# A change to a kernel

A Trainium2 kernel in Tile. Each change is traced through the code before it is run; then its result is given, and at the end why.

## The inputs

From the reference program:

~~~python
D_MODEL = 1024
BATCH = 1
SEQ = 256
DEPTH = 2
N_MIXERS = 4
ALPHA = (2 * DEPTH) ** 0.25
BETA = (8 * DEPTH) ** -0.25
LN_EPS = 1e-5
ML_HEADS = 4
ML_DV = D_MODEL // ML_HEADS
ML_DK = ML_DV // 2
ML_CHUNK = 64
ML_IN = 2 * ML_HEADS * ML_DK + 2 * D_MODEL + 4 * ML_HEADS
GLA_HEADS = 4
GLA_DK = D_MODEL // 2 // GLA_HEADS
GLA_DV = D_MODEL // GLA_HEADS
GLA_RANK = 16
GLA_TAU = 16.0
GLA_CHUNK = 32
GLA_IN = 2 * GLA_HEADS * GLA_DK + 2 * D_MODEL + 2 * GLA_RANK
LRU_WIDTH = D_MODEL
LRU_BLOCKS = 4
LRU_BW = LRU_WIDTH // LRU_BLOCKS
CONV_WIDTH = 4
LRU_C = 8.0
LRU_IN = 2 * LRU_WIDTH
MLA_HEADS = 8
MLA_NOPE = 128
MLA_ROPE = 64
MLA_DV = 128
MLA_Q_RANK = 384
MLA_KV_RANK = 256
MLA_IN = MLA_Q_RANK + MLA_KV_RANK + MLA_ROPE
ROPE_THETA = 10000.0
Q_BLOCK = 128
N_EXPERTS = 16
EXPERT_FF = 1024
CAPACITY_FACTOR = 2
N_MLSTM = (DEPTH - 0 + N_MIXERS - 1) // N_MIXERS
N_GLA = (DEPTH - 1 + N_MIXERS - 1) // N_MIXERS
N_LRU = (DEPTH - 2 + N_MIXERS - 1) // N_MIXERS
HEAD_DIM = 64
def setup_inputs(seed=0):
    out = dict(first_inputs(seed))
    for name, value in second_inputs(seed + 1).items():
        if name != "x":
            out[name + "_2"] = value
    for name, value in third_inputs(seed + 2).items():
        if name != "x":
            out[name + "_3"] = value
    return out
def setup_inputs(seed=0):
    import zlib
    import numpy as np
    out = dict(_drawn_inputs(seed))
    spreads = {}
    factors = {'mlstm_norm_g': 3.41,
     'gla_norm_g': 3.893,
     'l0_norm_g_2': 4.005,
     'l0_nsa_gate_b_2': 5.298,
     'l0_cmp_pe_k_2': 8.0,
     'mem_norm_g_2': 8.0,
     'pool_scale_3': 2.822,
     'c_w_in_3': 5.794,
     'c_w_out_3': 5.714,
     'rel_bias_3': 8.0,
     'final_norm_3': 2.789}
    for name, (base, spread) in spreads.items():
        noise = np.random.default_rng([zlib.crc32(name.encode()), seed]).standard_normal(out[name].shape)
        drawn = base * np.exp(spread * noise) if base else spread * noise
        out[name] = jnp.asarray(drawn.astype(out[name].dtype))
    for name, factor in factors.items():
        out[name] = (out[name] * factor).astype(out[name].dtype)
    return out
~~~

## The kernel

This version passes the check below. Parts that the changes do not touch are left out, as marked.

~~~python
import math
from contextlib import ExitStack
import numpy as np
import concourse.bass as bass
import concourse.tile as tile
from concourse import mybir
from concourse._compat import with_exitstack
import concourse._compat as _compat
def _quiet(msg, *args, **kwargs):
    kwargs.pop("level", None)
_compat.warn_once_per_call_stack = _quiet
_compat.log.warn_once_per_call_stack = _quiet
# ... lines 13 to 21 left out
OP = mybir.AluOpType
AX = mybir.AxisListType
PSUM = bass.MemoryType.PSUM
D = 1024
T = 256
P = 128
NT = 2
ALPHA = 4.0 ** 0.25
NEG = -1.0e30
def _consts():
# ... lines 32 to 48 left out
    wl = np.zeros((P, 2, 6, 2, 64), np.float32)
    pm = np.zeros((P, 7, P), np.float32)
    u, x = i[:, None], i[None, :]
    for l in range(7):
# ... lines 53 to 55 left out
        if l < 6:
            wl[:, 0, l, 0] = ((u >= m) & (u <= x))[:, odd]
            wl[:, 0, l, 1] = ((u > x) & (u < m))[:, ~odd]
            wl[:, 1, l, 0] = ((u >= x) & (u < m))[:, ~odd]
            wl[:, 1, l, 1] = ((u >= m) & (u < x))[:, odd]
        pm[:, l] = (u // (2 * w) == x // (2 * w)) & (u // w != x // w)
    c["c_gla"] = wl.reshape(P, 2, 6, P)
# ... lines 63 to 95 left out
class Net:
    def __init__(self, ctx, tc, a):
# ... lines 98 to 106 left out
        self.ps = pool("ps", 8, space=PSUM)
# ... lines 108 to 111 left out
        self.ident = self.const.tile([P, P], F32, name="ident")
        nc.scalar.dma_start(self.ident, a["c_ident"])
# ... lines 114 to 116 left out
        nc.vector.tensor_copy(self.identb, self.ident)
# ... lines 118 to 124 left out
    def plan(self, *jobs):
        for w, kt, c0, n in jobs:
            nk = max(d for d in range(1, kt + 1) if kt % d == 0 and d * n <= 2048)
            m = max(d for d in range(1, nk + 1) if nk % d == 0 and d * n <= 1024)
            for r0 in range(0, kt, nk):
# ... lines 130 to 135 left out
    def ahead(self):
        nc = self.nc
        while self.done < min(self.use + LOOK, self.limit):
# ... lines 139 to 144 left out
            h = self.split_p.tile([P, 1024], F32R, tag="wh", name="wh")
            l = self.split_p.tile([P, 1024], F32R, tag="wl", name="wl")
# ... lines 147 to 152 left out
    def piece(self, n):
        self.ahead()
        m, h, l, n_ = self.ready.pop(self.use)
        assert n_ == n, (n_, n)
        self.use += 1
        self.ahead()
        return m, h, l
    def back(self, *gens):
        self.bg.extend(gens)
    def pump(self, n=1):
        for _ in range(n):
            while self.bg:
                try:
                    next(self.bg[0])
                    break
                except StopIteration:
                    self.bg.pop(0)
    def drain(self):
        while self.bg:
            self.pump()
    def bank(self, shape, dt=F32):
        return self.ps.tile(shape, dt, tag="ps", name="ps")
    def dense(self, xT, kt, n, evac):
        nc = self.nc
        xh, xl = xT
        ps = [self.bank([P, 512])[:, :n] for _ in range(NT)]
        k0 = 0
        while k0 < kt:
            m, wh, wl = self.piece(n)
            for k in range(m):
                kk = k0 + k
                for t in range(NT):
                    s = slice(t * P, (t + 1) * P)
                    nc.tensor.matmul(ps[t], xh[:, kk, s], wh[:, k], start=kk == 0, stop=False)
                    nc.tensor.matmul(ps[t], xh[:, kk, s], wl[:, k], start=False, stop=False)
                    nc.tensor.matmul(ps[t], xl[:, kk, s], wh[:, k], start=False, stop=kk == kt - 1)
            k0 += m
            if k0 == kt:
                for t in range(NT):
                    evac(t, ps[t])
            yield
    def dense_T(self, xT, kt, n, evac):
        nc = self.nc
        xh, xl = xT
        nt = n // P
        ps = [self.bank([P, 2, T]) for _ in range(0, nt, 2)]
        k0 = 0
        while k0 < kt:
            m, wh, wl = self.piece(n)
            for k in range(m):
                kk = k0 + k
                for j in range(nt):
                    o, s = ps[j // 2][:, j % 2], slice(j * P, (j + 1) * P)
                    kw = dict(skip_group_check=True)
                    nc.tensor.matmul(o, wh[:, k, s], xh[:, kk], start=kk == 0 and j % 2 == 0, stop=False, **kw)
                    nc.tensor.matmul(o, wh[:, k, s], xl[:, kk], start=False, stop=False, **kw)
                    nc.tensor.matmul(o, wl[:, k, s], xh[:, kk], start=False, stop=kk == kt - 1, **kw)
            k0 += m
            if k0 == kt:
# ... lines 212 to 217 stand in the diff
        nc = self.nc
        yh, yl = yT
        j = 0
        while j < nk:
            m, wh, wl = self.piece(D)
            for k in range(m):
                first, last = o["k"] == 0, o["k"] == o["kt"] - 1
                for t in range(NT):
                    s = slice(t * P, (t + 1) * P)
                    for c in range(2):
                        cs = slice(c * 512, (c + 1) * 512)
                        for wt, y, f, l in ((wh, yh, first, False), (wl, yh, False, False), (wh, yl, False, last)):
                            nc.tensor.matmul(o["ps"][t][c], y[:, j + k, s], wt[:, k, cs], start=f, stop=l)
                o["k"] += 1
            j += m
            yield
    def out_end(self, o, xs, ys):
        nc, x = self.nc, self.x
        for c in range(2):
            for t in range(NT):
                s = slice(c * 512, (c + 1) * 512)
                if ys == 1.0:
                    nc.vector.scalar_tensor_tensor(x[:, t, s], x[:, t, s], xs, o["ps"][t][c], op0=OP.mult, op1=OP.add)
                else:
                    nc.vector.scalar_tensor_tensor(x[:, t, s], o["ps"][t][c], ys, x[:, t, s], op0=OP.mult, op1=OP.add)
    def bcast(self, ap, n, tag="bc"):
        t = self.bc.tile([P, n], F32, tag=tag, name=tag)
        self.nc.gpsimd.dma_start(t, bass.AP(tensor=ap.tensor, offset=ap.offset, ap=[[0, P], [1, n]]))
        return t
    def rsqrt(self, v, shape, eps, scale=1.0, pool=None):
        nc = self.nc
        pool = pool or self.sm
        s, y, q = (pool.tile(shape, F32, tag=f"rs_{n}", name=f"rs_{n}") for n in "syq")
        nc.vector.tensor_scalar(s, v, scale, eps, op0=OP.mult, op1=OP.add)
        yi, si = y.bitcast(I32), s.bitcast(I32)
        nc.vector.tensor_scalar(yi, si, 1, None, op0=OP.logical_shift_right)
        nc.vector.tensor_scalar(yi, yi, -1, 1597463007, op0=OP.mult, op1=OP.add)
        for _ in range(3):
            nc.vector.tensor_tensor(q, y, y, op=OP.mult)
            nc.vector.scalar_tensor_tensor(q, q, -0.5, s, op0=OP.mult, op1=OP.mult)
            nc.vector.scalar_tensor_tensor(y, q, 1.5, y, op0=OP.add, op1=OP.mult)
        return y
    def xT_tiles(self):
        return tuple(self.xtp.tile([P, 8, T], F32R, tag=t, name=t) for t in ("xTh", "xTl"))
    def yT_tiles(self, pool, kt, bufs=2):
        return tuple(pool.tile([P, kt, T], F32R, tag=t, name=t, bufs=bufs) for t in ("yTh", "yTl"))
    def to_T(self, src, w, dst, gain=None):
        nc = self.nc
        h, l = dst
        for j in range(0, w // P, 2):
            pt = self.bank([P, 2, T])
            for i in range(2):
                for t in range(NT):
                    nc.tensor.transpose(pt[:, i, t * P:(t + 1) * P], src[:, t, (j + i) * P:(j + i + 1) * P], self.ident)
            if gain is None:
                nc.scalar.activation(h[:, j:j + 2], pt, AF.Copy)
                nc.vector.tensor_tensor(l[:, j:j + 2], pt, h[:, j:j + 2], op=OP.subtract)
            else:
                for i in range(2):
                    g = gain[:, j + i:j + i + 1]
                    nc.scalar.activation(h[:, j + i], pt[:, i], AF.Copy, scale=g)
                    nc.vector.scalar_tensor_tensor(l[:, j + i], pt[:, i], g, h[:, j + i], op0=OP.mult, op1=OP.subtract)
    def stats(self, xs, c, out_mv):
        nc = self.nc
        st = self.sm.tile([P, 2, 6], F32, tag="st6", name="st6")
        w = xs.shape[-1] // c
        for i in range(c):
            nc.vector.bn_stats(st[:, i], xs[:, i * w:(i + 1) * w])
        nc.vector.bn_aggr(out_mv, st[:, :c])
    def layer_norm(self, g, b):
        nc, x = self.nc, self.x
        for t in range(NT):
            mv = self.sm.tile([P, 2], F32, tag="ln_mv", name="ln_mv")
            self.stats(x[:, t], 2, mv)
            r = self.rsqrt(mv[:, 1:], [P, 1], 1e-5)
            nmr = self.sm.tile([P, 1], F32, tag="ln_nmr", name="ln_nmr")
            nc.vector.scalar_tensor_tensor(nmr, mv[:, :1], -1.0, r, op0=OP.mult, op1=OP.mult)
            for c in range(2):
                s = slice(c * 512, (c + 1) * 512)
                nc.scalar.activation(x[:, t, s], x[:, t, s], AF.Identity, bias=nmr, scale=r)
                nc.vector.tensor_tensor(x[:, t, s], x[:, t, s], g[:, s], op=OP.mult)
                nc.vector.tensor_tensor(x[:, t, s], x[:, t, s], b[:, s], op=OP.add)
    def log_sigmoid(self, out, f, e):
        nc = self.nc
        nc.scalar.activation(e, f, AF.Abs)
        nc.scalar.activation(e, e, AF.Exp, scale=-1.0)
        nc.scalar.activation(e, e, AF.Ln, bias=1.0)
        nc.vector.scalar_tensor_tensor(out, f, 0.0, e, op0=OP.min, op1=OP.subtract)
    def mlstm_plan(self):
        w, wo = self.a["mlstm_w_in"][0], self.a["mlstm_w_out"][0]
        self.plan((w, 8, 3072, 16), *((w, 8, c, 512) for c in (512, 0, 1024, 1536, 2048, 2560)), (wo, 8, 0, D),
                  (self.a["moe_router"][0], 8, 0, 16))
    def mlstm(self):
        nc, a, x = self.nc, self.a, self.x
        H, DK, DV = 4, 128, 256
        tri = self.tri
        with self.tc.tile_pool(name="ml", bufs=1) as po, self.tc.tile_pool(name="ml2", bufs=2) as p2:
            sel = po.tile([4, 4, P], F32, name="sel")
            nc.scalar.dma_start(sel, a["c_sel"])
            gb = po.tile([P, 16], F32, name="gb")
            ap = a["mlstm_gate_b"]
            nc.scalar.dma_start(gb, bass.AP(tensor=ap.tensor, offset=ap.offset, ap=[[0, P], [1, 16]]))
            ng = self.bcast(a["mlstm_norm_g"], D)
# ... lines 321 to 328 stand in the diff
            sg = po.tile([P, NT, D], F32, name="sg")
            def ev_v(c):
                return lambda t, ps: nc.scalar.activation(v[:, t, c * 512:(c + 1) * 512], ps, AF.Copy)
            def ev_o(c):
                s = slice(c * 512, (c + 1) * 512)
                def ev(t, ps):
# ... lines 335 to 346 stand in the diff
            self.pump(1)
            pb = self.bank([P, NT, 2, H])
            for d in range(2):
                for t in range(NT):
                    far = t == 1 - d
                    nc.tensor.matmul(pb[:, t, d], tri[:, d], lf[:, t, d], start=True, stop=not far)
                    if far:
                        nc.tensor.matmul(pb[:, t, d], tri[:, 2], lf[:, 1 - t, d], start=False, stop=True)
            nc.vector.tensor_copy(B, pb)
            av = po.tile([P, NT, 2, H], F32, name="av")
            nc.vector.tensor_tensor(av, gt[:, :, :, 0, :], B, op=OP.subtract)
            self.pump(1)
            pa = self.bank([4, 2, T])
            for d in range(2):
                for t in range(NT):
                    nc.tensor.transpose(pa[:, d, t * P:(t + 1) * P], av[:, t, d], self.ident)
            mm = [po.tile([4, 2, 384], F32, name=f"mm{i}") for i in range(2)]
            for i in range(2):
                nc.gpsimd.memset(mm[i], 0.0)
            nc.vector.tensor_scalar(mm[0][:, 0, 128:], pa[:, 0], 0.0, None, op0=OP.max)
            nc.vector.tensor_scalar(mm[0][:, 1, :256], pa[:, 1], 0.0, None, op0=OP.max)
            for i in range(8):
                s, o, n = mm[i % 2], mm[1 - i % 2], 1 << i
                nc.vector.tensor_tensor(o[:, 0, 128:], s[:, 0, 128:], s[:, 0, 128 - n:384 - n], op=OP.max)
                nc.vector.tensor_tensor(o[:, 1, :256], s[:, 1, :256], s[:, 1, n:256 + n], op=OP.max)
                if i % 3 == 2:
                    self.pump(1)
            M = [mm[0][:, 0, 128:], mm[0][:, 1, :256]]
            self.pump(2)
            pm = self.bank([P, NT, 2, H])
            for d in range(2):
                for t in range(NT):
                    nc.tensor.transpose(pm[:, t, d], M[d][:, t * P:(t + 1) * P], self.ident[:4, :4])
            lim = po.tile([P, NT, 2, H], F32, name="lim")
            nc.vector.tensor_tensor(lim, pm, B, op=OP.add)
            nc.scalar.activation(lim, lim, AF.Exp, scale=-1.0)
            self.pump(1)
            W = [po.tile([P, 2, 384], F32, name=f"W{h}") for h in range(H)]
            for h in range(H):
                pe = [self.bank([P, 384]) for _ in range(2)]
                for t in range(NT):
                    o, r = (pe[0][:, :256], M[0]) if t == 0 else (pe[0][:, 256:], M[0][:, 128:])
                    nc.tensor.matmul(o, sel[:, h], r, start=True, stop=False)
                    nc.tensor.matmul(o[:, :P], self.identb, self.negb[:, 0], start=False, stop=True)
                for t in range(NT):
                    o, r = (pe[1][:, :128], M[1][:, :128]) if t == 0 else (pe[1][:, 128:], M[1])
                    nc.tensor.matmul(o, sel[:, h], r, start=True, stop=False)
                    nc.tensor.matmul(o[:, -P:], self.identb, self.negb[:, 1], start=False, stop=True)
                E = p2.tile([P, 2, 384], F32, tag="E", name="E")
                nc.scalar.activation(E[:, 0, :256], pe[0][:, :256], AF.Exp, bias=av[:, 0, 0, h:h + 1])
                nc.scalar.activation(E[:, 0, 256:], pe[0][:, 256:], AF.Exp, bias=av[:, 1, 0, h:h + 1])
                nc.scalar.activation(E[:, 1, :128], pe[1][:, :128], AF.Exp, bias=av[:, 0, 1, h:h + 1])
                nc.scalar.activation(E[:, 1, 128:], pe[1][:, 128:], AF.Exp, bias=av[:, 1, 1, h:h + 1])
                pS = self.bank([P, NT, T])
                for t in range(NT):
                    nc.tensor.matmul(pS[:, t], kT[:, h, t * P:(t + 1) * P], qT[:, h], start=True, stop=True)
# ... lines 403 to 409 left out
            for h in range(H):
# ... lines 411 to 421 left out
                            nc.tensor.matmul(pd[:, t, d:d + 1], wt, tri[:, 2, :1], start=i == 0, stop=i == len(pp) - 1)
                rd = p2.tile([P, NT, 2], F32, tag="rd", name="rd")
                nc.scalar.activation(rd, pd, AF.Abs)
                nc.vector.tensor_tensor(rd, rd, lim[:, :, :, h], op=OP.max)
                nc.vector.reciprocal(rd, rd)
                for t in range(NT):
                    hs = hh[:, t, h * DV:(h + 1) * DV]
                    nc.scalar.activation(hs, pn[t][:, 0], AF.Copy, scale=rd[:, t, :1])
                    nc.vector.scalar_tensor_tensor(hs, pn[t][:, 1], rd[:, t, 1:], hs, op0=OP.mult, op1=OP.add)
                    self.stats(hs, 1, mv[:, t, h])
                self.pump(2)
            self.drain()
            self.heads_out(po, hh, mv, sg, H, DV)
            self.layer_norm(*self.ln_gb(0, 0))
    def ln_gb(self, i, j):
        return self.bcast(self.a["ln_g"][i, j], D), self.bcast(self.a["ln_b"][i, j], D)
    def heads_out(self, po, hh, mv, sg, H, DV):
        nc = self.nc
        r = self.rsqrt(mv[:, :, :, 1], [P, NT, H], 1e-5)
        op = self.out_begin(8)
        full = self.xT_tiles()
        for h in range(H + 1):
            if h < H:
                s = slice(h * DV, (h + 1) * DV)
                for t in range(NT):
                    nc.vector.tensor_scalar(hh[:, t, s], hh[:, t, s], mv[:, t, h, :1], r[:, t, h:h + 1],
                                            op0=OP.subtract, op1=OP.mult)
                    nc.vector.tensor_tensor(hh[:, t, s], hh[:, t, s], sg[:, t, s], op=OP.mult)
                yT = tuple(q[:, 2 * h:2 * h + 2] for q in full)
                self.to_T(hh[:, :, s], DV, yT)
                self.back(self.out_feed(op, yT, 2))
            if h:
                self.pump(2)
        self.drain()
        self.out_end(op, ALPHA, 1.0)
    def gla_plan(self):
        w, wo = self.a["gla_w_in"][0], self.a["gla_w_out"][0]
        self.plan((w, 8, 3072, 32), *((w, 8, c, 512) for c in (512, 0, 1024, 1536, 2048, 2560)), (wo, 8, 0, D),
                  (self.a["moe_router"][1], 8, 0, 16))
    def gla(self):
        nc, a, x = self.nc, self.a, self.x
        H, DK, DV = 4, 128, 256
        with self.tc.tile_pool(name="gl", bufs=1) as po, self.tc.tile_pool(name="gl2", bufs=2) as p2:
            wl = po.tile([P, 2, 6, P], F32R, name="wl")
            nc.gpsimd.dma_start(wl, a["c_gla"])
            wt = po.tile([P, 6, P], F32R, name="wt")
            nc.gpsimd.dma_start(wt, a["c_glatop"])
            pair = po.tile([P, 7, P], mybir.dt.uint8, name="pair")
            nc.gpsimd.dma_start(pair, a["c_pair"])
            sg = po.tile([P, NT, D], F32, name="sg")
            gw = sg[:32, 0].rearrange("p (d n) -> p d n", d=2)
            nc.gpsimd.memset(gw, 0.0)
            nc.gpsimd.dma_start(gw[:16, 0], a["gla_gate_w"][0, 0])
            nc.gpsimd.dma_start(gw[16:, 1], a["gla_gate_w"][0, 1])
            gb = self.bcast(a["gla_gate_b"], 1024)
# ... lines 477 to 483 stand in the diff
            def ev_v(c):
                return lambda t, ps: nc.scalar.activation(v[:, t, c * 512:(c + 1) * 512], ps, AF.Copy)
            def ev_o(c):
                s = slice(c * 512, (c + 1) * 512)
                def ev(t, ps):
# ... lines 489 to 506 stand in the diff
            for t in range(NT):
                for d in range(2):
                    pl = self.bank([P, 512])
                    nc.tensor.matmul(pl, glT[:, t * P:(t + 1) * P], gw[:, d], start=True, stop=True)
                    nc.vector.tensor_tensor(f[:, t, d], pl, gb[:, d * 512:(d + 1) * 512], op=OP.add)
            nc.scalar.activation(e, f, AF.Abs)
            nc.scalar.activation(e, e, AF.Exp, scale=-1.0)
            self.pump(1)
            nc.scalar.activation(e, e, AF.Ln, bias=1.0)
            self.pump(1)
            for t in range(NT):
                nc.vector.scalar_tensor_tensor(f[:, t], f[:, t], 0.0, e[:, t], op0=OP.min, op1=OP.subtract)
                nc.scalar.activation(la[0][:, t], f[:, t], AF.Copy)
                nc.vector.tensor_tensor(la[1][:, t], f[:, t], la[0][:, t], op=OP.subtract)
                self.pump(2)
            hx = po.tile([P, NT, D], F32, tag="hx", name="hx")
            mv = po.tile([P, NT, H, 2], F32, name="mv")
            def decays(h, t):
                qk = p2.tile([P, 16, P], F32, tag="qk", name="qk")
                hs = slice(h * DK, (h + 1) * DK)
                kw = dict(skip_group_check=True)
                for b in range(4):
                    px = self.bank([P, 4, P])
                    flat = px.rearrange("p a b -> p (a b)")
                    first = True
                    if b < 3:
                        for l in (2 * b, 2 * b + 1):
                            w = 64 >> l
                            for d in range(2):
                                off = (l % 2) * 256 + (w if d == 0 else 0)
                                step = 128 - w if d == 0 else 128 + w
                                o = bass.AP(tensor=flat.tensor, offset=flat.offset + off,
                                            ap=[flat.ap[0], [step, 2], [2 * w, 64 // w], [1, w]])
                                for s in la:
                                    nc.tensor.matmul(o, s[:, t, d, hs], wl[:, d, l], start=first, stop=s is la[1], **kw)
                                    first = False
                    else:
                        dq, dk, iq, ik = ((1, 0, 0, 1), (0, 1, 2, 3))[t]
                        for j, d, i in ((0, 0, 4), (0, 1, 5), (1, dq, iq), (2, dk, ik)):
                            for s in la:
                                nc.tensor.matmul(px[:, j], s[:, t, d, hs], wt[:, i], start=first, stop=s is la[1], **kw)
                                first = False
                    n = 4 if b < 3 else 3
                    nc.scalar.activation(qk[:, 4 * b:4 * b + n], px[:, :n], AF.Exp, scale=1.0 / 16)
                q_, k_ = qT[:, h, t * P:(t + 1) * P], kT[:, h, t * P:(t + 1) * P]
                mul = lambda eng, o, y, n: eng.tensor_tensor(o, o, y[:, None, :].to_broadcast([P, n, P]), op=OP.mult)
                mul(nc.vector, qk[:, 0:12:2], q_, 6)
                mul(nc.gpsimd, qk[:, 1:12:2], k_, 6)
                mul(nc.vector, qk[:, 12:14], q_, 2)
                mul(nc.gpsimd, qk[:, 14:15], k_, 1)
                return qk
            def scores(h, t, qk, S):
                s = slice(t * P, (t + 1) * P)
                p0, p1 = self.bank([P, 4, P]), self.bank([P, 4, P])
                nc.tensor.matmul(p1[:, 3], kT[:, h, s], qT[:, h, s], start=True, stop=True)
# ... lines 562 to 599 left out
    def moe(self, i, mem=False):
        nc, a, x = self.nc, self.a, self.x
        E, CAP, EX = 16, 32, 3
        with self.tc.tile_pool(name="moe", bufs=1) as po, self.tc.tile_pool(name="moex", bufs=EX) as px, \
# ... lines 604 to 608 left out
            steps = [(g, name, k0, nk) for g in range(4) for name in ("moe_w_gate", "moe_w_up", "moe_w_down")
                     for k0, nk in ((0, 2), (2, 2), (4, 2), (6, 1), (7, 1))]
            count = [0]
            def load(g, name, k0, nk):
                out = []
                for e in range(4):
# ... lines 615 to 619 left out
                    else:
                        tag = "wh" if k0 == 6 else "wl"
                        r = self.split_p.tile([P, 1024], F32, tag=tag, name=tag)
                    rv = r.rearrange("p (k n) -> p k n", k=nk)
                    nc.sync.dma_start(rv, a[name][i, 4 * g + e].rearrange("(p k) n -> p k n", k=8)[:, k0:k0 + nk])
# ... lines 625 to 634 left out
            for _ in self.dense(xT, 8, E, ev_r):
# ... lines 636 to 640 left out
            for t in range(NT):
                nc.tensor.transpose(pa[:, t * P:(t + 1) * P], aff[:, t], self.ident)
            at = [po.tile([E, T], F32, name=f"at{j}") for j in range(3)]
            nc.vector.tensor_copy(at[0], pa)
            xh, xl = self.xT_tiles()
            for t in range(NT):
                xv = x[:, t].rearrange("p (m k) -> p k m", k=8)
                h_, l_ = (q[:, 4 * t:4 * t + 4].rearrange("p a (b m) -> p (a b) m", m=P) for q in (xh, xl))
# ... lines 649 to 660 left out
            for t in range(NT):
                nc.tensor.transpose(pm[:, t], mT[:, t * P:(t + 1) * P], self.ident[:E, :E])
# ... lines 663 to 672 left out
            for t in range(NT):
                nc.vector.tensor_tensor(Pm[:, t], slot[:, t, :, None].to_broadcast([P, E, CAP]),
                                        slots[:, None, :].to_broadcast([P, E, CAP]), op=OP.is_equal)
            xin = po.tile([P, 8, E * CAP], F32, name="xin")
            for k in range(8):
                pg = self.bank([P, 512])
                j = 0
                for t in range(NT):
                    for s in (xh, xl):
                        xs = s[:, 4 * t + k // 2, (k % 2) * P:(k % 2 + 1) * P]
                        nc.tensor.matmul(pg, xs, Pm[:, t].rearrange("p e c -> p (e c)"), start=j == 0, stop=j == 3)
                        j += 1
                if k % 2:
                    nc.vector.tensor_copy(xin[:, k], pg)
                else:
                    nc.scalar.activation(xin[:, k], pg, AF.Copy)
# ... lines 689 to 691 left out
            def late():
                for g in range(0, 4, 2):
                    pt = self.bank([P, 2, T])
                    for gg in range(2):
                        for t in range(NT):
                            nc.tensor.transpose(pt[:, gg, t * P:(t + 1) * P], Pf[:, t, g + gg], self.ident)
# ... lines 698 to 704 left out
                nc.vector.tensor_reduce(gv, gvt, axis=AX.X, op=OP.add)
# ... lines 706 to 711 left out
            def expert_mm(lhs):
                ps = [self.bank([P, 512]) for _ in range(2)]
                for _ in range(5):
                    g, name, k0, nk = next(it)
                    ws = load(g, name, k0, nk)
                    if g:
                        self.pump(1)
                    for k in range(nk):
                        for c in range(2):
                            for e in range(4):
                                kk = k0 + k
                                nc.tensor.matmul(ps[c][32 * e:32 * e + 32], lhs(kk, e), ws[e][:, k, c * 512:(c + 1) * 512],
                                                 start=kk == 0, stop=kk == 7, tile_position=(0, 32 * e))
                return ps
            for g in range(4):
                hsb = p2.tile([P, 1024], F32, tag="hsb", name="hsb", bufs=1)
                lhs_in = lambda k, e: xin[:, k, (4 * g + e) * 32:(4 * g + e + 1) * 32]
                pg = expert_mm(lhs_in)
                for c in range(2):
                    nc.scalar.activation(hsb[:, c * 512:(c + 1) * 512], pg[c], AF.Silu)
# ... lines 732 to 737 left out
                for k in range(0, 8, 4):
                    pt = self.bank([P, 4, P])
                    for kk in range(4):
                        nc.tensor.transpose(pt[:, kk], hv[:, k + kk], self.ident)
# ... lines 742 to 760 left out
            for t in range(NT):
                for c in range(2):
                    s = slice(c * 512, (c + 1) * 512)
                    nc.vector.scalar_tensor_tensor(x[:, t, s], x[:, t, s], ALPHA, py[t][c], op0=OP.mult, op1=OP.add)
# ... lines 765 to 767 left out
    def sin_cos(self, p, ang, shape, name):
# ... lines 769 to 773 left out
        for nm, shift in (("cos", 0.25), ("sin", 0.0)):
            k = p.tile(shape, F32, tag="sc_k", name="sc_k")
            o = self.const.tile(shape, F32, name=f"{name}_{nm}")
            nc.vector.tensor_scalar(k, ang, 1.0 / two_pi, shift, op0=OP.mult, op1=OP.add)
            nc.vector.tensor_scalar(k, k, 12582912.0, None, op0=OP.add)
            nc.vector.tensor_scalar(k, k, -12582912.0, None, op0=OP.add)
            nc.vector.scalar_tensor_tensor(o, k, -c1, ang, op0=OP.mult, op1=OP.add)
            nc.vector.scalar_tensor_tensor(o, k, -c2, o, op0=OP.mult, op1=OP.add)
            nc.vector.scalar_tensor_tensor(o, k, -c3, o, op0=OP.mult, op1=OP.add)
            if shift:
                nc.vector.tensor_scalar(o, o, math.pi / 2, None, op0=OP.add)
# ... lines 785 to 794 left out
    def rstd(self, src, p, scale=1.0):
# ... lines 796 to 799 left out
        nc.vector.tensor_tensor(ss, s2[:, :, 0], s2[:, :, 1], op=OP.add)
# ... lines 801 to 803 left out
    def prep(self):
        nc, a = self.nc, self.a
        with self.tc.tile_pool(name="prep", bufs=1) as p:
# ... lines 807 to 819 left out
            nc.tensor.transpose(pt, rows, self.ident[:80, :80])
# ... lines 821 to 849 left out
    def mem(self):
# ... lines 851 to 859 left out
        for i in range(2):
# ... lines 861 to 863 left out
            self.back(self.dense_T(mT, 8, 256, lambda j, ps, k=k: nc.scalar.activation(k[:, j:j + 2], ps, AF.Copy)),
                      self.dense(mT, 8, 256, lambda t, ps, v=v: nc.vector.tensor_copy(v[:, t], ps)))
    def pre(self, i, p):
        xT = self.xT_tiles()
        self.to_T(self.x, D, xT, gain=self.gains[:, i])
        return xT, self.rstd(self.x, p)
    def spread(self, r, p):
# ... lines 871 to 873 left out
        for t in range(NT):
            nc.vector.tensor_scalar(dg[:, t], self.ident, r[:, t:t + 1], None, op0=OP.mult)
# ... lines 876 to 879 left out
    def later(self, fn):
        fn()
        yield
# ... lines 883 to 885 left out
    def attend(self, p2, n, q_of, k_of, v_of, done, causal=True, mask=None, bias=None):
# ... lines 887 to 898 left out
        def scores(i):
# ... lines 900 to 904 left out
            if mask is not None:
                nc.tensor.matmul(ps, self.identb, mask(t)[:, None, :].to_broadcast([P, m, wd]), start=False, stop=True, **kw)
            elif causal:
                nc.tensor.matmul(ps[:, :, wd - P:], self.identb, self.negb[:, 1][:, None, :].to_broadcast([P, m, P]),
# ... lines 909 to 912 left out
            for j, h in enumerate(hs):
                o, src, sc = pr[:, j * wd:(j + 1) * wd], ps[:, j], 1.0
                if bias is not None:
                    nc.vector.tensor_tensor_reduce(out=o, in0=ps[:, j], in1=bias(h, t, wd), scale=-1.0, scalar=3.0e38,
                                                   op0=OP.add, op1=OP.min, accum_out=mx[t][:, h:h + 1])
# ... lines 918 to 920 left out
        def turn(i):
# ... lines 922 to 925 left out
            for j in range(nb):
                nc.tensor.transpose(pt[:, j], pr[:, j * P:(j + 1) * P], self.ident)
# ... lines 928 to 942 left out
        for i in range(len(groups) + 2):
# ... lines 944 to 947 left out
            yield
# ... lines 949 to 955 left out
    def even(self):
        nc, a = self.nc, self.a
        with self.tc.tile_pool(name="ev", bufs=1) as po, self.tc.tile_pool(name="ev2", bufs=2) as p2:
            gb = po.tile([P, 24], F32, name="gb")
            ap = a["l0_nsa_gate_b_2"]
            nc.gpsimd.dma_start(gb, bass.AP(tensor=ap.tensor, offset=ap.offset, ap=[[0, P], [1, 24]]))
# ... lines 962 to 982 left out
            def rot(dst, ps, t, nh):
# ... lines 984 to 986 left out
                cb = cos[:, t][:, None, None, :].to_broadcast([P, nh, 2, 32])
                sb = sin[:, t][:, None, :].to_broadcast([P, nh, 32])
# ... lines 989 to 992 left out
                nc.gpsimd.tensor_tensor(o[:, :, 1], o[:, :, 1], tm[:, :, 1], op=OP.add)
            def turned(o, src, scale=1.0):
                nt = o.shape[1]
                for j in range(0, nt, 2):
                    pt = self.bank([P, 2, T])
                    for i in range(2):
                        for t in range(NT):
                            nc.tensor.transpose(pt[:, i, t * P:(t + 1) * P], src(t, j + i), self.ident)
                    nc.scalar.activation(o[:, j:j + 2], pt, AF.Copy, scale=scale)
            def rotated():
                tmp = p2.tile([P, NT, 512], F32, tag="rq", name="rq")
                return tmp, self.dense(xT, 8, 512, lambda t, ps: rot(tmp[:, t], ps, t, 8))
# ... lines 1005 to 1021 left out
            def ev2(t, ps):
                dup(1, t, ps[:, :128])
                nc.scalar.activation(nvw[:, t], ps[:, 128:256], AF.Copy, scale=r[:, t:t + 1])
                nc.vector.scalar_tensor_tensor(gates[:, t], ps[:, 256:280], r[:, t:t + 1], gb, op0=OP.mult, op1=OP.add)
# ... lines 1026 to 1034 left out
            self.back(self.dense(xT, 8, 512, ev1), g_nq, self.dense(xT, 8, 280, ev2))
# ... lines 1036 to 1039 left out
            for j, nm in enumerate("kv"):
                nc.tensor.transpose(pp[:, j], pe[nm].rearrange("l g d -> l (g d)"), self.ident[:32, :32])
# ... lines 1042 to 1065 left out
            nc.vector.tensor_scalar(gates, gates, 1.0, None, op0=OP.add)
# ... lines 1067 to 1074 left out
            self.back(g_mq, g_mk, turn_later(mqT, mq_, 0.125),
                      self.dense(xT, 8, 512, lambda t, ps: nc.scalar.activation(mv[:, t], ps, AF.Copy, scale=r[:, t:t + 1])),
                      turn_later(mkT, mk_), self.dense(xT, 8, 512, ev_e),
                      self.dense(xT, 8, 512, ev_z(0, 512)), self.dense(xT, 8, 512, ev_z(512, 512)))
# ... lines 1079 to 1087 left out
            nc.vector.tensor_copy(hv, hid[1][:, None, :].to_broadcast([P, 4, 16]))
# ... lines 1089 to 1095 left out
            nc.vector.tensor_tensor(vcb, bd[:, :, None].to_broadcast([P, 8, 64]), pv[:, None, :].to_broadcast([P, 8, 64]), op=OP.mult)
# ... lines 1097 to 1099 left out
            def compressed():
# ... lines 1101 to 1106 left out
                cb = lambda j, n=8: cm[:, j][:, :, None, :].to_broadcast([P, NT, n, 16])
                for i in range(2):
                    nc.vector.tensor_tensor(sc[:, :, i::2], cb(0, 4), ps[i], op=OP.add)
                mx = po.tile([P, NT, 8], F32, name="cmx")
                nc.vector.tensor_reduce(mx, sc, axis=AX.X, op=OP.max)
                nc.vector.tensor_tensor(sc, sc, mx[:, :, :, None].to_broadcast([P, NT, 8, 16]), op=OP.subtract)
                nc.scalar.activation(sc, sc, AF.Exp)
                nc.vector.tensor_tensor(sc, sc, cb(1), op=OP.mult)
                nc.vector.tensor_reduce(mx, sc, axis=AX.X, op=OP.add)
# ... lines 1116 to 1118 left out
                yield
                pt = self.bank([P, NT, P])
                for t in range(NT):
                    nc.tensor.transpose(pt[:, t], sc[:, t].rearrange("p h n -> p (h n)"), self.ident)
                pcT = po.tile([P, NT, P], F32, name="pcT")
                nc.vector.tensor_copy(pcT, pt)
                yield
                for t in range(NT):
                    pc = self.bank([P, 8, 64])
                    nc.tensor.matmul(pc, pcT[:, t], vcb, start=True, stop=True)
                    nc.vector.tensor_tensor(yv[:, t, :8], pc, mx[:, t, :, None].to_broadcast([P, 8, 64]), op=OP.mult)
            def part(br):
                def done(t, ps, rc):
                    nc.vector.tensor_tensor(rc, rc, gates[:, t, 8 + 8 * br:16 + 8 * br], op=OP.mult)
                    tm = p2.tile([P, 512], F32, tag="rot", name="ot").rearrange("p (h d) -> p h d", d=64)
                    nc.vector.tensor_tensor(tm, ps, rc[:, :, None].to_broadcast([P, 8, 64]), op=OP.mult)
                    nc.gpsimd.tensor_tensor(yv[:, t, :8], yv[:, t, :8], tm, op=OP.add)
                return done
            def whole(y0, n):
                return lambda t, ps, rc: nc.vector.tensor_tensor(yv[:, t, y0:y0 + n], ps,
                                                                 rc[:, :, None].to_broadcast([P, n, 64]), op=OP.mult)
# ... lines 1140 to 1156 left out
            for k in range(0, 10, 2):
# ... lines 1158 to 1160 left out
                self.back(self.out_feed(op, yT, 2))
# ... lines 1162 to 1170 left out
    def odd(self):
        nc, a = self.nc, self.a
        H, DV = 4, 512
        with self.tc.tile_pool(name="od", bufs=1) as po, self.tc.tile_pool(name="od2", bufs=2) as p2:
# ... lines 1175 to 1188 left out
            def turn_eq():
                pt = self.bank([P, 2, T])
                for i in range(2):
                    for t in range(NT):
                        nc.tensor.transpose(pt[:, i, t * P:(t + 1) * P], eq[:, t, i * P:(i + 1) * P], self.ident)
                nc.scalar.activation(eqT, pt, AF.Copy)
            qk = [po.tile([P, 8, T], F32, tag=f"rqk{i}", name=f"rqk{i}") for i in range(2)]
            cb = cos[:, None, :].to_broadcast([P, 2, T])
            def ev_rot(i, c):
                def ev(j, ps):
# ... lines 1199 to 1204 left out
                    nc.gpsimd.tensor_tensor(o[:, 1], o[:, 1], tm[:, 1], op=OP.add)
# ... lines 1206 to 1209 left out
            def g_v(h):
                return self.dense(xT, 8, DV, lambda t, ps: nc.scalar.activation(v[h % 2][:, t], ps, AF.Copy, scale=r[:, t:t + 1]))
            def g_z(h):
                return self.dense(xT, 8, DV, lambda t, ps: nc.scalar.activation(sz[h % 2][:, t], ps, AF.Silu, scale=r[:, t:t + 1]))
# ... lines 1214 to 1245 left out
            def done(t, ps, rc):
                o = ym[:, t].rearrange("p (h d) -> p h d", d=64)
                nc.vector.tensor_tensor(o, ps, rc[:, :, None].to_broadcast([P, 4, 64]), op=OP.mult)
# ... lines 1249 to 1251 left out
            self.back(self.dense(xT, 8, 512, ev_e), *(self.dense_T(xT, 8, 512, ev_rot(i, c)) for c in range(2) for i in range(2)))
# ... lines 1253 to 1261 left out
            self.back(g_v(0), g_z(0))
# ... lines 1263 to 1268 left out
            for h in range(H):
# ... lines 1270 to 1272 left out
                if h < 3:
                    self.back(g_v(h + 1))
# ... lines 1275 to 1277 left out
                    self.back(g_z(h + 1))
# ... lines 1279 to 1281 left out
                    self.back(self.out_feed(op, yT, 4))
# ... lines 1283 to 1285 left out
            self.back(self.out_feed(op, yTm, 2))
            self.pump(1)
            yT = turn(3)
            self.back(self.out_feed(op, yT, 4))
# ... lines 1290 to 1301 left out
    def pre_final(self, p):
        nc, x = self.nc, self.x
        g = self.bcast(self.a["final_norm_g_2"], D)
        xT = self.xT_tiles()
        self.to_T(x, D, xT, gain=self.gains[:, 10])
# ... lines 1307 to 1314 left out
        nc.vector.tensor_tensor(ss, s2[:, :, 0], s2[:, :, 1], op=OP.add)
# ... lines 1316 to 1318 left out
    def ffn(self, which, layer):
        nc = self.nc
        with self.tc.tile_pool(name="ff", bufs=1) as po, self.tc.tile_pool(name="ff2", bufs=2) as p2:
# ... lines 1322 to 1325 left out
            def ev_g(g, m):
                return lambda t, ps: nc.scalar.activation(g[:, t, :m], ps, AF.Silu, scale=r[:, t:t + 1])
# ... lines 1328 to 1336 left out
            for i, (c, m) in enumerate(self.FF):
                g = p2.tile([P, NT, 512], F32, tag="g", name="g")
                self.back(self.dense(xT, 8, m, ev_g(g, m)))
# ... lines 1340 to 1342 left out
                self.back(self.dense(xT, 8, m, ev_u(g, m)))
                self.drain()
                if prev:
                    if op is None:
                        op = self.out_begin(2816 // P)
                    self.back(self.out_feed(op, hT, prev[1] // P))
                    if i == last:
                        self.pump(2)
                        hT = turn(g, m)
                        self.back(self.out_feed(op, hT, m // P))
# ... lines 1353 to 1358 left out
    def mix(self):
        nc, a = self.nc, self.a
        TAPS_POOL = tuple(range(3, 31, 3))
        with self.tc.tile_pool(name="mx", bufs=1) as po, self.tc.tile_pool(name="mx2", bufs=2) as p2:
# ... lines 1363 to 1372 left out
            Rb = R[:, None, :].to_broadcast([P, 2, T])
            pc = self.bank([P, 4, 40])
            for c in range(4):
                nc.tensor.transpose(pc[:, c, :35], cw_r[:, c * P:(c + 1) * P], self.ident[:35, :35])
# ... lines 1377 to 1391 left out
            self.back(self.dense_T(xT, 8, 256, ev_gate(0)), self.dense_T(xT, 8, 256, ev_val(0)),
                      self.dense_T(xT, 8, 256, ev_gate(2)), self.dense_T(xT, 8, 256, ev_val(2)),
                      self.dense(xT, 8, 512, lambda t, ps: nc.scalar.activation(up[:, t], ps, AF.Copy, scale=r[:, t:t + 1])))
# ... lines 1395 to 1397 left out
            def conv(c0):
# ... lines 1399 to 1406 left out
                for i, k in enumerate(TAPS_POOL[1:]):
                    tp = p2.tile([P, 2, T], F32, tag="tap", name="tap")
                    product(tp, k)
                    nc.gpsimd.tensor_tensor(o2[:, cs], o2[:, cs], tp, op=OP.add)
                    for kk in dve[i * len(dve) // n:(i + 1) * len(dve) // n]:
                        for c in (c0, c0 + 1):
                            nc.vector.scalar_tensor_tensor(o[:, c], z[:, c, 2 + kk:2 + kk + T], cw[:, c, kk:kk + 1], o[:, c],
                                                           op0=OP.mult, op1=OP.add)
                    yield
# ... lines 1416 to 1436 left out
            self.back(self.out_feed(op, yT, 4))
# ... lines 1438 to 1440 left out
            nc.vector.tensor_tensor(o, o, o2, op=OP.add)
# ... lines 1442 to 1448 left out
            nc.vector.tensor_tensor(o, o, mu[:, None, :].to_broadcast([P, 4, T]), op=OP.subtract)
# ... lines 1450 to 1461 left out
            self.back(self.out_feed(op, tuple(q[:, 4:] for q in yT), 4))
# ... lines 1463 to 1468 left out
    def dsa(self):
        nc, a = self.nc, self.a
        with self.tc.tile_pool(name="ds", bufs=1) as po, self.tc.tile_pool(name="ds2", bufs=2) as p2:
# ... lines 1472 to 1494 left out
            def ev_T(dst, c, s):
                sb = s[:, None, :].to_broadcast([P, 2, T])
                return lambda j, ps: nc.vector.tensor_tensor(dst[:, c + j:c + j + 2], ps, sb, op=OP.mult)
            def qkv(c):
                return (self.dense_T(xT, 8, 512, ev_T(qT, 4 * c, Rq)), self.dense_T(xT, 8, 512, ev_T(kT, 4 * c, R)),
                        self.dense(xT, 8, 512, lambda t, ps: nc.scalar.activation(v[:, t, c * 512:(c + 1) * 512], ps, AF.Copy,
                                                                                  scale=r[:, t:t + 1])))
            self.back(self.dense(xT, 8, 72, ev_k), self.dense_T(xT, 8, 512, ev_T(qiT, 0, R)), *qkv(0), *qkv(1))
            self.pump(3)
            pk = self.bank([P, T])
            for t in range(NT):
                nc.tensor.transpose(pk[:, t * P:(t + 1) * P], kd[:, t].rearrange("p a d -> p (a d)"), self.ident)
# ... lines 1507 to 1509 left out
            def indexer():
                sc = []
                for t in range(NT):
# ... lines 1513 to 1517 left out
                    for b in range(0, 4, per):
# ... lines 1519 to 1523 left out
                        for p in range(2):
                            rl = p2.tile([P, 512], F32, tag="rl", name="rl")[:, :per * wd].rearrange("p (a n) -> p a n", a=per)
                            nc.scalar.activation(rl, pr[p], AF.Relu)
                            for i in range(per):
# ... lines 1528 to 1531 left out
                                else:
                                    nc.vector.scalar_tensor_tensor(s0, rl[:, i], wc, s0, op0=OP.mult, op1=OP.add)
                        yield
                    nc.vector.tensor_tensor(s0, s0, neg256[:, T - wd:], op=OP.add)
                for i in range(8):
# ... lines 1537 to 1540 left out
                    yield
# ... lines 1542 to 1549 left out
            def att(c):
                def done(t, ps, rc):
                    nc.vector.tensor_tensor(y[c][:, t].rearrange("p (h d) -> p h d", d=64), ps,
                                            rc[:, :, None].to_broadcast([P, 8, 64]), op=OP.mult)
# ... lines 1554 to 1565 left out
            self.back(self.out_feed(op, yT, 4))
# ... lines 1567 to 1570 left out
            self.back(self.out_feed(op, yT, 4))
# ... lines 1572 to 1623 left out
~~~

## The check

Each version is built for the chip and then run in the instruction-level simulator with its race detector on. The run must end, and the outputs must be finite and agree with the reference within bounds. A version can fail by a data race, a semaphore race, a deadlock, NaN or inf, wrong values, a read of memory that it has not written, or a refusal by the build. The simulator fills memory that was never written with NaN and refuses most reads of bytes that still belong to an earlier tile. Tile gives a tile its slot at its first write; tiles of one tag take their slots in the order in which the code first writes them, while other ready work may be reordered; a deadlock over slots is found when the kernel is built.

## Change 1, to the kernel above

~~~diff
--- before.py
+++ after.py
@@ -212,6 +212,22 @@
                 for j in range(0, nt, 2):
                     evac(j, ps[j // 2][:, :min(2, nt - j)])
             yield
+    def dense_S(self, xT, kt, n, evac):
+        nc = self.nc
+        xh, xl = xT
+        ps = self.bank([n, T])
+        k0 = 0
+        while k0 < kt:
+            m, wh, wl = self.piece(n)
+            for k in range(m):
+                kk = k0 + k
+                nc.tensor.matmul(ps, wh[:, k], xh[:, kk], start=kk == 0, stop=False)
+                nc.tensor.matmul(ps, wh[:, k], xl[:, kk], start=False, stop=False)
+                nc.tensor.matmul(ps, wl[:, k], xh[:, kk], start=False, stop=kk == kt - 1)
+            k0 += m
+            if k0 == kt:
+                evac(ps)
+            yield
     def out_begin(self, kt):
         return dict(kt=kt, ps=[[self.bank([P, 512]) for _ in range(2)] for _ in range(NT)], k=0)
     def out_feed(self, o, yT, nk):
@@ -321,8 +337,7 @@
             xT = self.xT_tiles()
             self.to_T(x, D, xT)
             gt = po.tile([P, NT, 2, 2, H], F32, name="gt")
-            def ev_g(t, ps):
-                nc.vector.tensor_tensor(gt[:, t].rearrange("p a b c -> p (a b c)"), ps, gb, op=OP.add)
+            gT = po.tile([16, T], F32, name="gT")
             qT = po.tile([P, H, T], F32, name="qT")
             kT = po.tile([P, H, T], F32, name="kT")
             v = po.tile([P, NT, D], F32, name="v")
@@ -335,12 +350,16 @@
                     nc.scalar.activation(sg[:, t, s], ps, AF.Sigmoid)
                     nc.gpsimd.tensor_tensor(sg[:, t, s], sg[:, t, s], ng[:, s], op=OP.mult)
                 return ev
-            self.back(self.dense(xT, 8, 16, ev_g),
+            self.back(self.dense_S(xT, 8, 16, lambda ps: nc.vector.tensor_copy(gT, ps)),
                       self.dense_T(xT, 8, 512, lambda j, ps: nc.vector.tensor_copy(kT[:, j:j + 2], ps)),
                       self.dense_T(xT, 8, 512, lambda j, ps: nc.scalar.activation(qT[:, j:j + 2], ps, AF.Copy, scale=DK ** -0.5)),
                       self.dense(xT, 8, 512, ev_v(0)), self.dense(xT, 8, 512, ev_v(1)),
                       self.dense(xT, 8, 512, ev_o(0)), self.dense(xT, 8, 512, ev_o(1)))
             self.pump(2)
+            pg = self.bank([P, NT, 16])
+            for t in range(NT):
+                nc.tensor.transpose(pg[:, t], gT[:, t * P:(t + 1) * P], self.ident[:16, :16])
+            nc.vector.tensor_tensor(gt.rearrange("p t a b c -> p t (a b c)"), pg, gb[:, None, :].to_broadcast([P, NT, 16]), op=OP.add)
             lf = po.tile([P, NT, 2, H], F32, name="lf")
             B = po.tile([P, NT, 2, H], F32, name="B")
             self.log_sigmoid(lf, gt[:, :, :, 1, :], B)
@@ -477,7 +496,7 @@
             ng = self.bcast(a["gla_norm_g"], D)
             xT = self.xT_tiles()
             self.to_T(x, D, xT)
-            glr = po.tile([P, NT, 32], F32, name="glr")
+            glT = po.tile([32, T], F32, name="glT")
             qT = po.tile([P, H, T], F32, name="qT")
             kT = po.tile([P, H, T], F32, name="kT")
             v = po.tile([P, NT, D], F32, name="v")
@@ -489,18 +508,12 @@
                     nc.scalar.activation(sg[:, t, s], ps, AF.Silu)
                     nc.gpsimd.tensor_tensor(sg[:, t, s], sg[:, t, s], ng[:, s], op=OP.mult)
                 return ev
-            self.back(self.dense(xT, 8, 32, lambda t, ps: nc.vector.tensor_copy(glr[:, t], ps)),
+            self.back(self.dense_S(xT, 8, 32, lambda ps: nc.vector.tensor_copy(glT, ps)),
                       self.dense_T(xT, 8, 512, lambda j, ps: nc.vector.tensor_copy(kT[:, j:j + 2], ps)),
                       self.dense_T(xT, 8, 512, lambda j, ps: nc.scalar.activation(qT[:, j:j + 2], ps, AF.Copy, scale=DK ** -0.5)),
                       self.dense(xT, 8, 512, ev_v(0)), self.dense(xT, 8, 512, ev_v(1)),
                       self.dense(xT, 8, 512, ev_o(0)), self.dense(xT, 8, 512, ev_o(1)))
             self.pump(2)
-            pg = self.bank([32, T])
-            for t in range(NT):
-                nc.tensor.transpose(pg[:, t * P:(t + 1) * P], glr[:, t], self.ident)
-            glT = po.tile([32, T], F32, name="glT")
-            nc.vector.tensor_copy(glT, pg)
-            self.pump(1)
             la = [po.tile([P, NT, 2, 512], F32R, name=f"la{i}") for i in range(2)]
             f = po.tile([P, NT, 2, 512], F32, tag="hx", name="f")
             e = p2.tile([P, 16 * P], F32, tag="qk", name="e").rearrange("p (t d n) -> p t d n", t=NT, d=2)
~~~

### Trace

1. The hunks, in order:
   - `dense_S` is new. It allocates one PSUM tile `[n, T]` of tag "ps" and takes pieces with `self.piece(n)`. It runs three matmuls per k, with weights stationary and xT moving, and calls `evac(ps)` once.
   - mlstm: `ev_g` goes and `gT [16, T]` comes in pool "ml".
   - mlstm: the first job becomes `dense_S(xT, 8, 16, ...)`. After `pump(2)`, a bank `pg [P, NT, 16]` takes two transposes, and one vector add with broadcast `gb` writes `gt`.
   - gla: `glr` goes and `glT [32, T]` is allocated earlier.
   - gla: the first job becomes `dense_S(xT, 8, 32, ...)`. The transposes, the `glT` copy and one `self.pump(1)` are removed.

2. `dense_S` shapes. For n = 16 and kt = 8, `plan` gives nk = 8 (8·16 = 128 ≤ 2048) and m = 8. For n = 32, 8·32 = 256 ≤ 1024, so m = 8 again. There is one trip: kk = 0 starts, kk = 3 accumulates, and kk = 7 stops on the `wl` term. `wh[:, k]` is [128, n] and `xh[:, kk]` is [128, 256], so lhsT.T @ rhs is [n, 256]. That is 1 KiB per partition, inside one bank, and N is 256 ≤ 512. The products are hi·hi, hi·lo and lo·hi, the same three terms as before. Layout and arithmetic close.

3. Does the start flag clear anything of another group? The Trainium skill's PSUM page says a `first_mm` clears the 2 KiB bank over the written quadrants. `bank` gives each live tile its own bank, and `dense_S` has one group in it, so only one start is issued there. This closes. The Trainium skill states no minimum stationary width for float32r, so a 16-column stationary operand remains a small open risk.

4. Writers of `gT`. `pump(2)` runs `next(self.bg[0])`. The first pump runs all of `dense_S`, including `evac(ps)`, which is `nc.vector.tensor_copy(gT, ps)`, before the yield. The second pump meets StopIteration, pops it, and runs the first piece of the kT job. `gT` is therefore written in code order before `nc.tensor.transpose(pg[:, t], gT[:, t * P:(t + 1) * P], self.ident[:16, :16])`.

5. mlstm transposes. The input is [16, 128], the identity 16×16 and the output [128, 16] at columns 0..15 for t = 0 and 16..31 for t = 1. Both lie in one fp32 bank and neither accumulates, so the second's bit clearing loses nothing. The add takes one PSUM operand (`pg`) and one SBUF operand (`gb`), which is legal for VectorE. `gt.rearrange("p t a b c -> p t (a b c)")` is [128, 2, 16], matching `gb[:, None, :].to_broadcast([P, NT, 16])`. All of `gt` is written before `log_sigmoid` reads it.

6. gla `glT` contents. Previously `glT` was the transpose of `glr`. Now `dense_S` yields [32, 256] directly. Channel c sits on partition c and token on the free axis, so `glT[:, t * P:(t + 1) * P]` as lhsT against `gw[:, d]` (32 partitions) is unchanged in meaning. It is written by the first pump of `pump(2)`. This closes.

7. `gw` lives in `sg[:32, 0]`, and `ev_o` later overwrites `sg`. Fewer pumps only move `ev_o` later in code order, still after the `pl` matmuls. Tile orders the write after those reads, so this closes.

8. PSUM pressure. The first job uses one bank instead of two, and kT holds two open banks across pumps, as before. Removing the gla `pg` frees one more allocation. No cycle appears in the printed lines. SBUF growth in mlstm is 1 KiB per partition for `gT`. gla loses `glr` (256 bytes), and `glT` is only moved.

9. What did the removed `self.pump(1)` carry? In gla each width-512 job has nk = 4 (4·512 = 2048) and m = 2 (2·512 = 1024), so four pieces and four pumps. The evac comes only when `k0 == kt`, at the fourth piece. Reaching the end of qT therefore needs 1 + 4 + 4 = 9 pumps.
   - Before the change: 2, then 1 (removed), 1 after Exp, 1 after Ln, and 2 + 2 in the t loop. The total is 9, so qT's evac was issued in the last pump.
   - After the change: 2 + 1 + 1 + 2 + 2 = 8. Pump 1 is `dense_S`, pumps 2..5 are kT, and pumps 6..8 are qT pieces 1..3. The fourth qT piece is not issued.

10. The mlstm budget for comparison: `pump(2)`, 1 before `pb`, 1 before `pa`, 2 in the scan (i = 2 and 5), then 2, then 1. That totals 9 again, and `pS` then reads `kT[:, h, ...]` and `qT[:, h]`. There the count is kept and the read is covered, because `dense_S` takes one pump as `dense` did.

11. Readers in gla. After the t loop, `hx` and `mv` are allocated and the functions are defined. `decays` has no pump in its body. It takes `q_ = qT[:, h, t * P:(t + 1) * P]` and runs `mul(nc.vector, qk[:, 0:12:2], q_, 6)`. `scores` uses `qT[:, h, s]` in a matmul. Does anything write qT before the first call? Its only printed writer is the evac `nc.scalar.activation(qT[:, j:j + 2], ps, AF.Copy, ...)`, due at pump 9. At the last printed pump this instruction does not exist. Tile derives dependencies from traced order, so a read traced first cannot wait for a later write.

12. The call sites of `decays` and `scores` are left out, so a pump ahead of the first `decays` cannot be excluded. On the printed lines there is none, and the pump budget that used to land exactly on qT's evac is one short.

13. Would that read be finite and merely wrong? `qT` is fresh in pool "gl" with nothing written to it; its evac covers j = 0 and j = 2 together at the end. The vector multiply would read bytes never written under that name, so the failure is the read itself. NaN in the products would be its consequence.

14. Weighing. The new arithmetic, the transposes and `gT`/`glT` hold. The fault met first on the printed lines is in gla: eight pumps leave qT's evac unissued when `decays` multiplies by `q_`. It would hold on every schedule, subject only to the left-out call site. The forecast is a read of qT before it is written.

Verdict before the run: it reads memory that it has not written, or goes out of bounds (chance of passing: 35 in 100).

### Result

The version read memory that it had not written, or went out of bounds.

~~~text
RuntimeError: Attempt to read data for sbuf tensor qT_2997 (id: 466) accessed memory that's potentially conflicting with
  - xin_1384 (line 689, id: 175)
~~~

## Trying a fix

Steps 9 and 11 found this: in the message, `qT_2997` (id 466) is gla's `qT`, read at pump 8 of 9 with its evac unissued, and `xin_1384` (id 175, line 689) is the `moe` tile whose bytes it still holds. The `self.pump(1)` is owed.

~~~diff
--- before.py
+++ after.py
@@ -515,4 +515,5 @@
                       self.dense(xT, 8, 512, ev_o(0)), self.dense(xT, 8, 512, ev_o(1)))
             self.pump(2)
+            self.pump(1)
             la = [po.tile([P, NT, 2, 512], F32R, name=f"la{i}") for i in range(2)]
             f = po.tile([P, NT, 2, 512], F32, tag="hx", name="f")
~~~

The count returns to 2 + 1 + 1 + 1 + 2 + 2 = 9, so the fourth `qT` piece and its evac are traced before `decays` reads `q_`. `dense_S` and the direct `glT` stay. The pump stands where it stood before, with one PSUM tile fewer around it, so no new slot pressure arises. mlstm already counts nine. What remains is a value error or a fault in the part of gla that the first message hid, which looks unlikely. Chance of passing: 93 in 100.

The patched version passed the check.

The run confirms that one more `self.pump(1)` ahead of the `la` loop cures the read, in the simulator; the patched version was not run on a chip. The patch takes back one deleted line and keeps `dense_S` and the direct `glT`, giving up none of the rest of the change. mlstm's nine pumps need no mending. "read at pump 8 of 9" is inexact: the read is emitted after the eighth pump has returned and before the ninth piece. That `decays` makes it rests on a left-out call site.

## Why change 1 failed

What decides the case is that Tile by itself makes a read depend only on a write emitted before it, and that the check refuses most reads of bytes still belonging to an earlier tile. The first comes from how Tile tracks dependencies, through the accesses to each tile in the order in which the code emits them; the second is part of the stated check. Before the change, the deleted `self.pump(1)` protected these lines: it brought the count to the pump that emits qT's evac. A run on the chip would go wrong too: the code emits the read before its only printed producer, so it would use leftover bytes (not run).

The trace in hindsight. Step 9 decided it, and step 10's count of nine for mlstm holds as well.

Step 13 ends wrongly: "NaN in the products would be its consequence". The message shows that the bytes still belonged to an earlier tile, so they were its leftovers, not NaN fill. The checker refused the read before any product of `qT` could be formed.

Steps 11 and 12 rested on left-out call sites. The result settles that no pump before the first read made up the count. The patched version also settles, in the simulator, step 3's doubt over 16 stationary columns.

To carry over. When a removed block contains a call that advances background generators, recount the advances up to the first reader of each tile those generators write; the call may be what emits the producer.
